# A change to a kernel

A Trainium2 kernel in raw Bass for eight cores. Each change is traced through the code before it is run; then its result is given, and at the end why.

## The inputs

From the reference program:

~~~python
D_MODEL = 1024
BATCH = 4
SEQ = 4096
DEPTH = 2
DEC_BATCH = 128
DEC_SEQ = 4
PAST_LEN = 16384
ATT_HEADS = 8
ATT_KV_HEADS = 2
HEAD_DIM = 64
GROUP = ATT_HEADS // ATT_KV_HEADS
ATT_WIDTH = ATT_HEADS * HEAD_DIM
KV_WIDTH = ATT_KV_HEADS * HEAD_DIM
WINDOW = 128
Q_BLOCK = 128
ROT_DIM = HEAD_DIM // 4
ROPE_THETA = 500000.0
HG_HEADS = 4
HG_DK = 128
HG_DV = 128
HG_KEY_WIDTH = HG_HEADS * HG_DK
HG_VAL_WIDTH = HG_HEADS * HG_DV
HG_CHUNK = 32
MIX_WIDTH = ATT_WIDTH + HG_VAL_WIDTH
IN_WIDTH = ATT_WIDTH + 2 * KV_WIDTH + 2 * HG_KEY_WIDTH + 2 * HG_VAL_WIDTH
D_FF = 4 * D_MODEL
EPS = 1e-6
def setup_inputs(seed: int = 0) -> dict:
    key = jax.random.key(seed)
    ks = jax.random.split(key, 16)
    f32 = jnp.float32
    nrm = lambda k, shape: jax.random.normal(k, shape, dtype=f32)
    return {
        'x_prompt': nrm(ks[0], (BATCH, SEQ, D_MODEL)),
        'x_sample': nrm(ks[1], (DEC_BATCH, DEC_SEQ, D_MODEL)),
        'cache_k': nrm(ks[2], (DEPTH, DEC_BATCH, WINDOW, ATT_KV_HEADS, HEAD_DIM)),
        'cache_v': nrm(ks[3], (DEPTH, DEC_BATCH, WINDOW, ATT_KV_HEADS, HEAD_DIM)),
        'state_hgrn': 0.3 * nrm(ks[4], (DEPTH, DEC_BATCH, HG_HEADS, HG_DK, HG_DV)),
        'attn_norm': 1.0 + 0.02 * nrm(ks[5], (DEPTH, D_MODEL)),
        'w_in': nrm(ks[6], (DEPTH, D_MODEL, IN_WIDTH)) * D_MODEL ** -0.5,
        'att_sinks': 0.5 * nrm(ks[7], (DEPTH, ATT_HEADS)),
        'hgrn_lower_bounds': 0.1 * nrm(ks[8], (DEPTH, HG_KEY_WIDTH)),
        'hgrn_out_norm': 1.0 + 0.02 * nrm(ks[9], (DEPTH, HG_DV)),
        'w_o': nrm(ks[10], (DEPTH, MIX_WIDTH, D_MODEL)) * MIX_WIDTH ** -0.5,
        'mlp_norm': 1.0 + 0.02 * nrm(ks[11], (DEPTH, D_MODEL)),
        'w_up': nrm(ks[12], (DEPTH, D_MODEL, D_FF)) * D_MODEL ** -0.5,
        'w_down': nrm(ks[13], (DEPTH, D_FF, D_MODEL)) * D_FF ** -0.5,
        'final_norm': 1.0 + 0.02 * nrm(ks[14], (D_MODEL,)),
    }
~~~

## The kernel

This version passes the check below. Parts that the changes do not touch are left out, as marked.

~~~python
import numpy as np
from contextlib import ExitStack
import concourse.bass as bass
import concourse.mybir as mybir
from concourse.bass_utils import run_bass_kernel_spmd
F32 = mybir.dt.float32
BF16 = mybir.dt.bfloat16
AF = mybir.ActivationFunctionType
ALU = mybir.AluOpType
AX = mybir.AxisListType
D = 1024
SEQ = 4096
NA = 21
NM = 11
GS = 6
NSMP = 16
PAST = 16384
EPS = 1e-6
# ... lines 19 to 25 stand in the diff
        self.nc = nc
        self.es = es
        self.eng = {'pe': nc.tensor, 'act': nc.scalar, 'dve': nc.vector, 'pool': nc.gpsimd, 'sp': nc.sync}
# ... lines 29 to 31 left out
        self.last_write = {}
# ... lines 33 to 35 left out
    def _wait(self, e, tok):
        key, val = tok
        if self.seen[e].get(key, 0) >= val:
            return
        self.seen[e][key] = val
        self.eng[e].wait_ge(self.semh[key], val)
    def op(self, e, fn, reads=(), writes=(), dma=None):
        deps = []
        for r in reads:
            if r in self.last_write:
                deps.append(self.last_write[r])
        for w in writes:
            rs = self.reads_since.get(w, ())
            if rs:
                deps.extend(rs)
            elif w in self.last_write:
                deps.append(self.last_write[w])
        mx = {}
        for key, val in deps:
            if key == 'pe' and e == 'pe' and dma is None:
                continue
            if val > mx.get(key, 0):
                mx[key] = val
        for key, val in mx.items():
            self._wait(e, (key, val))
        self.nins += 1
        if dma is None:
            self.cnt[e] += 1
            tok = (e, self.cnt[e])
            fn(self.eng[e]).then_inc(self.semh[e], 1)
        else:
            k = 'dma:' + dma
            if k not in self.semh:
                self.semh[k] = self.es.enter_context(self.nc.semaphore('d%d' % len(self.semh)))
            self.dma_cnt[k] = self.dma_cnt.get(k, 0) + 16
            tok = (k, self.dma_cnt[k])
            fn(self.eng[e]).then_inc(self.semh[k], 16)
        for r in reads:
            self.reads_since.setdefault(r, []).append(tok)
        for w in writes:
# ... lines 76 to 81 stand in the diff
        for e in self.ENGS:
            for t in toks:
                self._wait(e, t)
    def emit(self):
        self.barrier()
def bc(ap, axis, shape):
    return ap.unsqueeze(axis).broadcast_to(shape)
def build_program():
    nc = bass.Bass("TRN2", target_bir_lowering=False)
    def din(name, shape, dt=F32):
        return nc.dram_tensor(name, list(shape), dt, kind="ExternalInput").ap()
    def dout(name, shape):
        return nc.dram_tensor(name, list(shape), F32, kind="ExternalOutput").ap()
    def dscr(name, shape):
        return nc.dram_tensor(name, list(shape), F32, kind="Internal").ap()
# ... lines 97 to 99 left out
    ck = din("ck", [2, NSMP, 128, 128])
    cv = din("cv", [2, NSMP, 128, 128])
    st_in = din("st_in", [2, NSMP, 4, 128, 128])
    gains = din("gains", [48, 128])
# ... lines 104 to 113 left out
    c_identb = din("c_identb", [128, 128])
# ... lines 115 to 118 left out
    c_negm = din("c_negm", [128, 3, 128])
    c_mrel = din("c_mrel", [2, 128, 128])
    c_mkd = din("c_mkd", [2, 128, 128])
    c_ma = din("c_ma", [2, 128, 128])
    c_indp = din("c_indp", [128, 16])
    c_inds = din("c_inds", [128, 16])
    c_mc0 = din("c_mc0", [128, 128])
    c_mns = din("c_mns", [128, 128])
# ... lines 127 to 138 left out
    with ExitStack() as es:
# ... lines 140 to 148 left out
        X = [sb("X%d" % i, [128, D]) for i in range(4)]
# ... lines 150 to 156 left out
        negm = sb("negm", [128, 3, 128], BF16)
        mrel = sb("mrel", [128, 2, 128]); mkd = sb("mkd", [128, 2, 128]); ma = sb("ma", [128, 2, 128], BF16)
        indp = sb("indp", [128, 16]); inds = sb("inds", [128, 16])
        mc0 = sb("mc0", [128, 128], BF16); mns = sb("mns", [128, 128], BF16)
# ... lines 161 to 164 left out
        EPS_AP = sb("eps_ap", [128, 1])
        sst_ = sb("sstat", [128, 16])
        ss, rstd, nrstd, dmy = [sst_[:, i:i + 1] for i in range(4)]
# ... lines 168 to 172 left out
        ft = sb("ft", [128, 6 * 512])
        FT = [ft[:, i * 512:(i + 1) * 512] for i in range(6)]
        FK = ['ft%d' % i for i in range(6)]
        qa, e1, qh, fg, kk, cl = FT
        QA, E1, QH, FG, KK, CL = FK
# ... lines 178 to 181 left out
        vaug = [sb("vaug%d" % i, [128, 2, 65], BF16) for i in range(3)]
        pT = [sb("pT%d" % i, [128, 4, 128], BF16) for i in range(2)]
        den = sb("den", [128, 4]); rden = sb("rden", [128, 4])
        mix = sb("mix", [128, D], BF16)
# ... lines 186 to 192 left out
        qeT = tq[:, 0:4, :]; qeTs = tq[:, 4:8, :]; mixT = tq[:]
# ... lines 194 to 197 left out
        S = [sb("S%d" % l, [128, 4, 128]) for l in range(2)]
# ... lines 199 to 202 left out
        FB = [ps("FB0", [128, 512]), ps("FB1", [128, 512])]
        BB = [ps("BB0", [128, 512]), ps("BB1", [128, 512]), ps("BB2", [128, 512])]
        UB = ps("UB", [128, 512])
        DB = [ps("DB0", [128, 512]), ps("DB1", [128, 512])]
        BK = ['BB0', 'BB1', 'BB2']
        P = Prog(nc, es)
# ... lines 209 to 213 left out
        def bfv(bank):
            return bank[:].bitcast(BF16)
        def fb():
            i = nxt('fb')
# ... lines 218 to 225 stand in the diff
                P.op('pool', lambda e: e.dma_start(out=w_o_sb[:, hf * 4:hf * 4 + 4, :], in_=w_o[l][hf * 512:(hf + 1) * 512, :].rearrange("(k p) n -> p k n", p=128)), writes=['w_o%d' % hf], dma='lw_o%d' % hf)
# ... lines 227 to 231 left out
        def load_wd(l, p_, slot):
            wd = ring[slot][1]
            for hf in range(2):
# ... lines 235 to 241 stand in the diff
            P.op('sp', lambda e: e.dma_start(out=t[:], in_=d), writes=[t.name], dma='c%d' % i)
        def load_cs(c0, n):
            P.op('sp', lambda e: e.dma_start(out=cosp[:, 0:n, :], in_=c_cosp[:, c0:c0 + n, :]), writes=['cosp'], dma='l_cos')
            P.op('sp', lambda e: e.dma_start(out=sinp[:, 0:n, :], in_=c_sinp[:, c0:c0 + n, :]), writes=['sinp'], dma='l_sin')
        def load_onb(l):
            P.op('sp', lambda e: e.dma_start(out=onb[:], in_=onorm[l:l + 1, :].partition_broadcast(128)), writes=['onb'], dma='l_onb')
        load_cs(0, NA)
# ... lines 249 to 263 stand in the diff
        P.op('act', lambda e: e.activation(out=lb1[:], in_=lb1[:], func=AF.Exp), reads=['lb1'], writes=['lb1'])
        P.op('dve', lambda e: e.tensor_scalar_add(out=lb1[:], in0=lb1[:], scalar1=1.0), reads=['lb1'], writes=['lb1'])
# ... lines 266 to 284 stand in the diff
            if slot is None:
# ... lines 286 to 288 left out
            def f(e):
                e.activation(out=jk[0:np_], in_=xt.rearrange("p (k t) -> p k t", k=8), func=AF.Square, accum_out=s_[0:np_])
                return e.activation(out=dmy, in_=dmy, func=AF.Copy)
            P.op('act', f, reads=[xkey], writes=jkeys + [sskey, 'dmy'])
            P.op('act', lambda e: e.activation(out=s_[0:np_], in_=s_[0:np_], func=AF.Ln, scale=1.0 / D, bias=EPS_AP[0:np_]), reads=[sskey, 'eps_ap'], writes=[sskey])
# ... lines 294 to 331 left out
        def rotary(src, nh, cos_ap, sin_ap, skey, dst, dkey, perm):
            x1_ = src[:, :, 0:8]; x2_ = src[:, :, 8:16]
            cb = bc(cos_ap, 1, [128, nh, 8]); sn = bc(sin_ap, 1, [128, nh, 8])
# ... lines 335 to 344 left out
        def tr_bf(bank, bkey, srcs, skeys, col0=0):
            def f(e):
                ins = None
                for i, s_ in enumerate(srcs):
                    ins = e.transpose(bfv(bank)[:, col0 + i * 128:col0 + i * 128 + 128], s_, identb[:])
                return ins
            P.op('pe', f, reads=list(skeys) + ['identb'], writes=[bkey])
# ... lines 352 to 361 left out
        def F_tile(t):
            l, sl, par, is_smp, last = t['l'], t['sl'], t['par'], t['smp'], t['last']
# ... lines 364 to 444 left out
        def hg_norm(par):
            po, pk = BB[2], BK[2]
            def fsq(e):
                for h in range(4):
                    e.activation(out=atm[:, h, :], in_=po[:, h * 128:(h + 1) * 128], func=AF.Square, accum_out=sso[:, h:h + 1])
                return e.activation(out=dmy, in_=dmy, func=AF.Copy)
            P.op('act', fsq, reads=[pk], writes=['atm', 'sso', 'dmy'])
            P.op('act', lambda e: e.activation(out=sso[:], in_=sso[:], func=AF.Ln, scale=1.0 / 128.0, bias=EPS_AP[:]), reads=['sso', 'eps_ap'], writes=['sso'])
            P.op('act', lambda e: e.activation(out=rso[:], in_=sso[:], func=AF.Exp, scale=-0.5), reads=['sso'], writes=['rso'])
            def fmx(e):
                ins = None
                for h in range(4):
                    ins = e.scalar_tensor_tensor(out=mix[:, 512 + h * 128:512 + (h + 1) * 128], in0=po[:, h * 128:(h + 1) * 128], scalar=rso[:, h:h + 1],
                                                 in1=gate[par][:, h * 128:(h + 1) * 128], op0=ALU.mult, op1=ALU.mult)
                return ins
# ... lines 460 to 470 stand in the diff
                for hf in range(2):
                    def fw(e):
                        ins = None
                        for kc in range(hf * 4, hf * 4 + 4):
                            ins = e.matmul(bank[:], lhsT=mixT[:, kc, :], rhs=w_o_sb[:, kc, half * 512:(half + 1) * 512], start=(kc == 0), stop=(kc == 7))
# ... lines 476 to 480 left out
            P.op('sp', lambda e: e.dma_start(out=xp[t['g'] * 128:(t['g'] + 1) * 128, :], in_=xt[:]), reads=[xkey], writes=['xp%d' % t['g']], dma='oX%d' % t['xs'])
            ready.add(t['g'])
        def B_tile(t):
# ... lines 484 to 486 left out
            bgc, bgk = bg[par], 'bg%d' % par
            if t['scale_S']:
                P.op('pool', lambda e: e.tensor_scalar(out=S[0][:], in0=S[0][:], scalar1=mB, scalar2=None, op0=ALU.mult), reads=['S0', 'role'], writes=['S0'])
            P.op('pool', lambda e: e.tensor_copy(out=Sp[:], in_=S[0][:]), reads=['S0'], writes=['Sp'])
            tr_bf(BB[0], BK[0], [qe[:, h, :] for h in range(4)], ['qe'])
            P.op('act', lambda e: e.activation(out=qeT.rearrange("p h t -> p (h t)"), in_=bfv(BB[0])[:, 0:512], func=AF.Copy), reads=[BK[0]], writes=['tq0'])
            yield 1
            tr_bf(BB[1], BK[1], [ke[:, h, :] for h in range(4)], ['ke'])
            kev = bfv(BB[1])[:, 0:512].rearrange("p (h c t) -> p h c t", h=4, c=4)
            P.op('dve', lambda e: e.tensor_copy(out=Kc[0], in_=kev[:, :, 0, :]), reads=[BK[1]], writes=['Kc0'])
            for i in range(1, 4):
                c0 = (0, 0, 2, 5)[i]
# ... lines 499 to 506 stand in the diff
                    for i in range(4):
                        ins = e.matmul(BB[0][0:32 * (i + 1), h * 128 + 32 * i:h * 128 + 32 * i + 32], lhsT=Kc[i][:, h, :], rhs=qeT[:, h, 32 * i:32 * i + 32], start=True, stop=True)
                return ins
# ... lines 510 to 515 stand in the diff
                ins = None
                for h in range(4):
                    ins = e.matmul(BB[1][:, h * 128:(h + 1) * 128], lhsT=kd[par][:, h * 128:(h + 1) * 128], rhs=vhc[:, h * 128:(h + 1) * 128], start=True, stop=True)
                return ins
            P.op('pe', fu, reads=['kd%d' % par, vhk], writes=[BK[1]])
            def fupd(e):
                ins = None
                for h in range(4):
                    ins = e.scalar_tensor_tensor(out=S[0][:, h, :], in0=S[0][:, h, :], scalar=bgc[:, h, 13:14], in1=BB[1][:, h * 128:(h + 1) * 128], op0=ALU.mult, op1=ALU.add)
                return ins
            P.op('dve', fupd, reads=['S0', bgk, BK[1]], writes=['S0'])
# ... lines 527 to 542 left out
            for g in range(2):
                for bi, (kp, mk) in enumerate(blocks):
# ... lines 545 to 553 left out
                    def fpv_emit(psi=psi, kp=kp, bi=bi, g=g):
# ... lines 555 to 560 left out
                        P.op('pe', fpv, reads=['pT%d' % psi, 'vaug%d' % kp], writes=[BK[2]])
                        if bi == nb - 1:
                            finish_g(l, g, BB[2], BK[2])
# ... lines 564 to 568 left out
        def fence(a, b):
            P.op('pool', lambda e: e.memset(sst_[:, 10:11], 0.0), reads=[], writes=list(a) + list(b) + ['dmy2'])
        def B_sample(t):
# ... lines 572 to 583 stand in the diff
            P.op('dve', lambda e: e.tensor_copy(out=Kc[3], in_=bfv(BB[1])[:, 0:512].rearrange("p (h t) -> p h t", h=4)), reads=[BK[1]], writes=['Kc3'])
            yield 1
            def fa(e):
                ins = None
                for h in range(4):
                    ins = e.matmul(BB[0][:, h * 128:(h + 1) * 128], lhsT=Kc[3][:, h, :], rhs=qeT[:, h, :], start=True, stop=True)
                return ins
            P.op('pe', fa, reads=['Kc3', 'tq0'], writes=[BK[0]])
            P.op('dve', lambda e: e.tensor_tensor(out=atm[:], in0=BB[0][:].rearrange("p (h t) -> p h t", h=4), in1=bc(ma[:, 1, :], 1, [128, 4, 128]), op=ALU.mult),
                 reads=[BK[0], 'ma'], writes=['atm'])
            def fo(e):
                ins = None
                for h in range(4):
                    ins = e.matmul(BB[2][:, h * 128:(h + 1) * 128], lhsT=atm[:, h, :], rhs=vhc[:, h * 128:(h + 1) * 128], start=(h == 0), stop=False, skip_group_check=True)
                return ins
            P.op('pe', fo, reads=['atm', vhk], writes=[BK[2]])
# ... lines 600 to 606 stand in the diff
                P.op('dve', lambda e: e.memset(pT[i_][:], 0.0), writes=['pT%d' % i_])
            def ld_v(c):
                for g in range(2):
                    P.op('pool', lambda e: e.dma_start(out=vcs[c % 2][:, :, g, 0:64], in_=cv[sl, c * 4:(c + 1) * 4, :, g * 64:(g + 1) * 64].rearrange("j k d -> k j d")),
                         reads=['vcs%d' % (c % 2)] if g else [], writes=['vcs%d' % (c % 2)], dma='l_vc%d_%d' % (c % 2, g))
            def ld_st(j):
                s_ = j % 3
                P.op('sp', lambda e: e.dma_start(out=sst[s_], in_=st_in[sl, j].rearrange("h k v -> k h v")), writes=['sst%d' % s_], dma='l_st%d' % s_)
# ... lines 615 to 617 left out
            ld_st(1)
            yield 1
# ... lines 620 to 626 stand in the diff
                P.op('act', lambda e: e.activation(out=atm[:].rearrange("p h d -> p (h d)"), in_=kd[par][:], func=AF.Copy, scale=inds[:, j:j + 1]), reads=['kd%d' % par, 'inds'], writes=['atm'])
                yield 1
                for g in range(2):
# ... lines 630 to 634 left out
                    P.op('dve', lambda e: e.tensor_tensor(out=psl, in0=psl, in1=bc(mc0[:, j:64:16], 1, [128, 4, 4]), op=ALU.mult), reads=['pT%d' % g, 'mc0'], writes=['pT%d' % g])
# ... lines 636 to 650 left out
                for g in range(2):
                    psl = pT[g][:, :, j:64:16]
                    def fpv(e):
                        ins = None
                        for hh in range(4):
                            ins = e.matmul(BB[g][:, hh * 128:hh * 128 + 65], lhsT=pT[g][:, hh, :], rhs=vcs[c % 2][:, j % 4, g, :], start=(j == 0 and hh == 0), stop=False, skip_group_check=True)
                        return ins
                    P.op('pe', fpv, reads=['pT%d' % g, 'vcs%d' % (c % 2)], writes=[BK[g]])
                    P.op('dve', lambda e: e.memset(psl, 0.0), writes=['pT%d' % g])
                P.op('dve', lambda e: e.tensor_tensor(out=sst[s_], in0=sst[s_], in1=bc(bgc[:, :, j], 2, [128, 4, 128]), op=ALU.mult), reads=['sst%d' % s_, bgk], writes=['sst%d' % s_])
                P.op('dve', lambda e: e.tensor_tensor(out=sst[s_].rearrange("p h d -> p (h d)"), in0=sst[s_].rearrange("p h d -> p (h d)"), in1=bank[:], op=ALU.add), reads=['sst%d' % s_, bkey], writes=['sst%d' % s_])
                P.op('sp', lambda e: e.dma_start(out=ns_s[sl, j].rearrange("h k v -> k h v"), in_=sst[s_]), reads=['sst%d' % s_], dma='o_st%d' % s_)
                if j + 2 < NSMP:
                    ld_st(j + 2)
                if j % 4 == 3 and c + 2 < 4:
                    ld_v(c + 2)
                yield 1
            hg_norm(par)
            for g in range(2):
                bank, bkey = fb()
                P.op('pe', lambda e: e.matmul(bank[:], lhsT=kT[t['kv']][64 * g:64 * g + 64, :], rhs=qTc[64 * g:64 * g + 64, :, :], start=True, stop=True), reads=['kT%d' % t['kv'], qTk], writes=[bkey])
                P.op('act', lambda e: e.activation(out=pT[g][:].rearrange("p h t -> p (h t)"), in_=bank[:], func=AF.Exp, scale=0.125), reads=[bkey], writes=['pT%d' % g])
                P.op('pool', lambda e: e.tensor_tensor(out=pT[g][:], in0=pT[g][:], in1=bc(mns[:], 1, [128, 4, 128]), op=ALU.mult), reads=['pT%d' % g, 'mns'], writes=['pT%d' % g])
            yield 1
            for g in range(2):
                def fpv(e):
                    ins = None
                    for hh in range(4):
                        ins = e.matmul(BB[g][:, hh * 128:hh * 128 + 65], lhsT=pT[g][:, hh, :], rhs=vaug[t['kv']][:, g, :], start=False, stop=True, skip_group_check=True)
# ... lines 680 to 685 left out
        def K_tile(t):
# ... lines 687 to 695 left out
            if i == NA - 1:
# ... lines 697 to 704 left out
                tr_bf(bank, bkey, [kab[:]], ['kab'])
                P.op('act', lambda e: e.activation(out=kT[t['kv']][:], in_=bfv(bank)[:, 0:128], func=AF.Copy), reads=[bkey], writes=['kT%d' % t['kv']])
# ... lines 707 to 713 left out
            P.op('act', lambda e: e.activation(out=vh[par][:], in_=bank[:], func=AF.Copy, scale=rs), reads=[bkey, rk], writes=['vh%d' % par])
            lb_ops(kkp, KKp, fgp, FGp, e1p, E1p, False)
# ... lines 716 to 721 stand in the diff
                for h in range(4):
                    ins = e.matmul(BB[2][:, h * 16:h * 16 + 16], lhsT=fgp[:, h * 128:(h + 1) * 128], rhs=indp[:], start=True, stop=True)
                return ins
            P.op('pe', fbg, reads=[FGp, 'indp'], writes=[BK[2]])
            P.op('act', lambda e: e.activation(out=e1p, in_=BB[par][:], func=AF.Exp), reads=[BK[par]], writes=[E1p])
            P.op('act', lambda e: e.activation(out=bg[par][:], in_=BB[2][:, 0:64].rearrange("p (h c) -> p h c", h=4), func=AF.Exp), reads=[BK[2]], writes=['bg%d' % par])
            P.op('pool', lambda e: e.tensor_tensor(out=kd[par][:], in0=kkp, in1=e1p, op=ALU.mult), reads=[KKp, E1p], writes=['kd%d' % par])
# ... lines 729 to 744 left out
        tiles = []
# ... lines 746 to 764 left out
        for i in range(NA):
            add('T', kv=kvn(), l=0, part=0, i=i, ci=i, par=flip(), pmask=None if i == 0 else 1)
        add('S', kv=kv_[0], l=0, part=0, smp=True, sl=0, par=par_[0], i=NA)
        for i in range(NM):
            add('T', kv=kvn(), l=1, part=1, i=i, ci=i, par=flip(), pmask=2 if i == 0 else 1, scale_S=(i == 0), last=(i == NM - 1))
        for i in range(NA):
            add('K', kv=(kv_[0] + 1) % 3, l=2, part=2, i=i, par=i % 2)
        for i in range(NM):
            add('T', kv=kvn(), l=2, part=3, i=i, ci=i, par=flip(), last=(i == NM - 1))
        add('S', kv=kv_[0], l=2, part=3, smp=True, sl=1, par=par_[0], i=NM)
# ... lines 775 to 781 stand in the diff
        def can_load(t):
            if t['part'] in (0,):
                return True
            if t['part'] == 1:
                return ('x1', t['i']) in stored
            if t['part'] == 2:
                return ('x1', t['i']) in stored
            if t['smp']:
                return ('x1', NA) in stored
            return ('x2', t['i']) in stored
        def load_x(t):
            xs, i = t['xs'], t['i']
            xt, xkey = X[xs], 'X%d' % xs
            dm = 'lX%d' % xs
# ... lines 796 to 801 stand in the diff
                if t['k'] > 0:
                    ld(xt[:], xkey, x_a[i * 128:(i + 1) * 128, :], dm)
            elif t['part'] == 1:
                ld(xt[:], xkey, x_m[i * 128:(i + 1) * 128, :], dm)
                ld(X[3][:], 'X3', x1[i * 128:(i + 1) * 128, :], 'lX3', ['x1_%d' % i])
                P.op('dve', lambda e: e.scalar_tensor_tensor(out=xt[:], in0=X[3][:], scalar=mA, in1=xt[:], op0=ALU.mult, op1=ALU.add), reads=['X3', 'role', xkey], writes=[xkey])
            elif t['part'] == 2:
                ld(xt[:], xkey, x1[i * 128:(i + 1) * 128, :], dm, ['x1_%d' % i])
            else:
                ld(xt[:], xkey, x2[i * 128:(i + 1) * 128, :], dm, ['x2_%d' % i])
                if NM + i < NA:
                    ld(X[3][:], 'X3', x1[(NM + i) * 128:(NM + i + 1) * 128, :], 'lX3', ['x1_%d' % (NM + i)])
                P.op('pool', lambda e: e.tensor_scalar(out=xt[:], in0=xt[:], scalar1=mB, scalar2=None, op0=ALU.mult), reads=['role', xkey], writes=[xkey])
                if NM + i < NA:
                    P.op('dve', lambda e: e.scalar_tensor_tensor(out=xt[:], in0=X[3][:], scalar=mA, in1=xt[:], op0=ALU.mult, op1=ALU.add), reads=['X3', 'role', xkey], writes=[xkey])
        BLOCKED = 'blocked'
        loaded = set()
        def want_x(k):
# ... lines 820 to 825 stand in the diff
                while k not in loaded:
                    want_x(k)
                    if k not in loaded:
                        yield BLOCKED
                t = tiles[k]
                if k > 0 and tiles[k - 1]['part'] != t['part']:
                    if t['part'] == 1:
                        load_cs(NA, NM)
                    elif t['part'] == 2:
                        load_cs(NA + NM, NM)
                        P.op('sp', lambda e: e.dma_start(out=cosp[:, NM, :], in_=c_cosp[:, NA - 1, :]), writes=['cosp'], dma='l_cos2')
                        P.op('sp', lambda e: e.dma_start(out=sinp[:, NM, :], in_=c_sinp[:, NA - 1, :]), writes=['sinp'], dma='l_sin2')
                    if t['part'] in (1, 3):
                        load_onb(t['l'])
                if t['smp']:
                    P.op('sp', lambda e: e.dma_start(out=nk_s[t['sl'], :, 0:124, :], in_=ck[t['sl'], :, 4:128, :]), dma='o_ckc')
                    P.op('sp', lambda e: e.dma_start(out=nv_s[t['sl'], :, 0:124, :], in_=cv[t['sl'], :, 4:128, :]), dma='o_cvc')
            def Fg(k):
                yield from start_F(k)
                want_x(k + 1)
                yield from F_tile(tiles[k])
            def switch_w(k):
                if k + 1 < n and tiles[k + 1]['l'] != tiles[k]['l']:
                    load_w_in(tiles[k + 1]['l'], (3, 4, 1, 0, 2, 5) if tiles[k + 1]['kind'] == 'K' else range(6))
# ... lines 850 to 859 stand in the diff
                    kk_ = k
                    while True:
                        if kk_ < n and tiles[kk_]['kind'] == 'K' and (not ks or (len(ks) < 2 and ks[0][1] >= 5)):
                            while kk_ not in loaded:
                                want_x(kk_)
                                if kk_ not in loaded:
                                    yield BLOCKED
                            if kk_ == k:
                                yield from start_F(k)
                            want_x(kk_ + 1)
# ... lines 870 to 873 left out
                        for g_ in list(ks):
                            try:
                                next(g_[0])
                                g_[1] += 1
                                yield
                            except StopIteration:
                                ks.remove(g_)
                    k = kk_
                    kvc = tiles[k]['kv']
                    pv_, kq_ = (kvc + 2) % 3, (kvc + 1) % 3
                    for (a, b_, ka_, kb_) in [(S[0][:].rearrange("p h d -> p (h d)"), S[1][:].rearrange("p h d -> p (h d)"), 'S0', 'S1'),
                                              (kT[pv_][:], kT[kq_][:], 'kT%d' % pv_, 'kT%d' % kq_),
# ... lines 886 to 895 stand in the diff
                    for _ in gb:
                        yield
# ... lines 898 to 903 stand in the diff
                f_done = False
                for nf in gb:
                    yield
                    for _ in range(nf or 0):
                        if f_done:
                            break
                        try:
                            r = next(gf)
                            yield r
                        except StopIteration:
# ... lines 914 to 956 left out
        def mlp():
            for gi, grp in enumerate(GROUPS):
# ... lines 959 to 963 left out
                for p_ in range(NPASS + 1):
                    for ci, ch in enumerate(chunks):
                        if p_ == NPASS and ci > 0:
                            break
                        ups, downs = [], []
                        if p_ == 0:
                            for slot in ch:
                                t = grp[slot]
                                while t['g'] not in ready:
                                    yield BLOCKED
                                if (gi, slot) not in done_pro:
                                    while slot in wait_fin:
# ... lines 976 to 986 stand in the diff
                            c0 = ch[0] * 128
                            ntok = sum(rows(grp[s_]) for s_ in ch)
                            ui = nxt('u')
                            hk = ['hm%d' % s_ for s_ in ch]
                            for fc in range(4):
                                def up(fc=fc, slot_w=slot_w, ui=ui, c0=c0, ntok=ntok, hk=hk):
# ... lines 993 to 1034 left out
                        iu = idn = 0
                        while iu < nu or idn < nd:
# ... lines 1037 to 1048 stand in the diff
                                ng, np2 = nq // NPASS, nq % NPASS
                                if ng < len(GROUPS):
                                    load_wd(GROUPS[ng][0]['l'], np2, nq % 2)
                        prev = (ch, slot_w, ui, p_, gi) if p_ < NPASS else None
# ... lines 1053 to 1058 left out
        def try_pro(gi, slot):
            if gi + 1 >= len(GROUPS) or slot >= len(GROUPS[gi + 1]):
                return
            t = GROUPS[gi + 1][slot]
# ... lines 1063 to 1065 left out
            done_pro.add((gi + 1, slot))
            later(4, ld)
            later(9, st)
            wait_pro.add((gi + 1, slot))
# ... lines 1070 to 1104 stand in the diff
    return nc
def _consts(role):
    c = {}
    c['c_identf'] = np.eye(128, dtype=np.float32)
    c['c_identb'] = np.eye(128, dtype=np.float32)
# ... lines 1110 to 1113 left out
    mid = list(range(NM)) if role == 0 else list(range(NA, 32))
    order = list(range(NA)) + mid + ([min(NM + i, 31) for i in range(NM)] if role == 0 else mid)
# ... lines 1116 to 1157 left out
    mns = (same_s & (tt[:, None] <= tt[None, :])).astype(np.float32)
# ... lines 1159 to 1161 left out
def kernel(x_prompt, x_sample, cache_k, cache_v, state_hgrn, attn_norm, w_in, att_sinks,
# ... lines 1163 to 1172 left out
    for role in range(2):
        ls = [0, 1 - role, 1]
        gains = np.concatenate([attn_norm[ls].reshape(24, 128), mlp_norm[ls].reshape(24, 128)], axis=0)
# ... lines 1176 to 1185 left out
    for c in range(8):
        sl = slice(c * NSMP, (c + 1) * NSMP)
# ... lines 1188 to 1208 left out
~~~

## The check

Each version is built for the chip and then run in the instruction-level simulator with its race detector on. The run must end, and the outputs must be finite and agree with the reference within bounds. A version can fail by a data race, a semaphore race, a deadlock, NaN or inf, wrong values, a read of memory that it has not written, or a refusal by the build. The simulator fills memory that was never written with NaN and refuses most reads of bytes that still belong to an earlier tile.

## Change 1, to the kernel above

~~~diff
--- before.py
+++ after.py
@@ -19,7 +19,6 @@
 INW = 2816
 DFF = 4096
 NPASS = 8
-MIX_RATE = 1.1
 class Prog:
     ENGS = ('pe', 'act', 'dve', 'pool', 'sp')
     def __init__(self, nc, es):
@@ -76,6 +75,10 @@
             self.last_write[w] = tok
             self.reads_since[w] = []
         return tok
+    def wait_for(self, e, keys):
+        for r in keys:
+            if r in self.last_write:
+                self._wait(e, self.last_write[r])
     def barrier(self, skip=()):
         toks = [(k, v) for k, v in self.dma_cnt.items() if not any(k.startswith('dma:' + s) for s in skip)] + \
                [(k, self.cnt[k]) for k in self.ENGS if self.cnt[k]]
@@ -218,8 +221,11 @@
             return FB[i], 'FB%d' % i
         WGRP = [(0, 512), (512, 768), (768, 1280), (1280, 1792), (1792, 2304), (2304, 2816)]
         def load_w_in(l, order=range(6)):
-            for gi in order:
+            order = list(order)
+            for n_, gi in enumerate(order):
                 c0, c1 = WGRP[gi]
+                if n_ >= 2:
+                    P.wait_for('pool', ['w_in_g%d' % order[n_ - 2]])
                 P.op('pool', lambda e: e.dma_start(out=w_in_sb[:, :, c0:c1], in_=w_in[l][:, c0:c1].rearrange("(k p) n -> p k n", p=128)), writes=['w_in_g%d' % gi], dma='lw_in%d' % gi)
         def load_w_o(l):
             for hf in range(2):
@@ -235,7 +241,18 @@
                 P.op('pool', lambda e: e.dma_start(out=wd[:, hf * 2:hf * 2 + 2, :], in_=w_dn[l][p_ * 512 + hf * 256: p_ * 512 + (hf + 1) * 256, :].rearrange("(k p) n -> p k n", p=128)),
                      writes=['wd%d_%d' % (slot, hf)], dma='lrd%d_%d' % (slot, hf))
         P.op('sp', lambda e: e.dma_start(out=X[0][:], in_=x_a[0:128, :]), writes=['X0'], dma='lX0')
+        P.op('pool', lambda e: e.dma_start(out=identb[:], in_=c_identb), writes=['identb'], dma='cb0')
+        P.op('pool', lambda e: e.memset(dmy, 0.0), writes=['dmy'])
+        P.op('pool', lambda e: e.memset(EPS_AP[:], EPS), writes=['eps_ap'])
+        P.op('pool', lambda e: e.dma_start(out=negm[:], in_=c_negm), writes=['negm'], dma='cb1')
+        P.op('pool', lambda e: e.dma_start(out=ma[:], in_=c_ma.rearrange("a p n -> p a n")), writes=['ma'], dma='cb9')
+        for i in range(3):
+            P.op('pool', lambda e: e.memset(vaug[i][:], 1.0), writes=['vaug%d' % i])
+        for l in range(2):
+            P.op('pool', lambda e: e.memset(S[l][:], 0.0), writes=['S%d' % l])
         load_w_in(0)
+        gstage = ft[0:48, 1024:1152]
+        P.op('sp', lambda e: e.dma_start(out=gstage, in_=gains), writes=[QH], dma='c19')
         cl_list = [(identf, c_identf), (coss, c_coss), (sins, c_sins),
                    (indp, c_indp), (inds, c_inds), (role, c_role)]
         for i, (t, d) in enumerate(cl_list):
@@ -249,15 +266,9 @@
         load_onb(0)
         P.op('sp', lambda e: e.dma_start(out=mrel[:], in_=c_mrel.rearrange("a p n -> p a n")), writes=['mrel'], dma='c20')
         P.op('sp', lambda e: e.dma_start(out=mkd[:], in_=c_mkd.rearrange("a p n -> p a n")), writes=['mkd'], dma='c21')
-        cb_list = [(identb, c_identb), (negm, c_negm), (mc0, c_mc0), (mns, c_mns)]
-        for i, (t, d) in enumerate(cb_list):
-            P.op('pool', lambda e: e.dma_start(out=t[:], in_=d), writes=[t.name], dma='cb%d' % i)
-        P.op('pool', lambda e: e.dma_start(out=ma[:], in_=c_ma.rearrange("a p n -> p a n")), writes=['ma'], dma='cb9')
         P.op('sp', lambda e: e.dma_start(out=esink[:].rearrange("p l h -> p (l h)"), in_=sinks.rearrange("l h -> (l h)").unsqueeze(0).partition_broadcast(128)), writes=['esink'], dma='c11')
-        gstage = ft[0:48, 1024:1152]
         lbr = ft[:, 0:1024].rearrange("p (l c) -> p l c", l=2)
         P.op('sp', lambda e: e.dma_start(out=ft[:, 0:1024], in_=lbraw.rearrange("l c -> (l c)").unsqueeze(0).partition_broadcast(128)), writes=[QA, E1], dma='c12')
-        P.op('sp', lambda e: e.dma_start(out=gstage, in_=gains), writes=[QH], dma='c19')
         P.op('sp', lambda e: e.dma_start(out=fing[:], in_=fin_g.partition_broadcast(128)), writes=['fing'], dma='c10')
         P.op('act', lambda e: e.activation(out=esink[:], in_=esink[:], func=AF.Exp), reads=['esink'], writes=['esink'])
         P.op('dve', lambda e: e.tensor_tensor(out=lb1[:], in0=lbr[:, 0, :], in1=lbr[:, 1, :], op=ALU.subtract), reads=[QA, E1], writes=['lb1'])
@@ -266,19 +277,18 @@
         P.op('dve', lambda e: e.reciprocal(out=lb1[:], in_=lb1[:]), reads=['lb1'], writes=['lb1'])
         P.op('pe', lambda e: e.transpose(FB[0][:, 0:48], gstage, identf[0:48, 0:48]), reads=[QH, 'identf'], writes=['FB0'])
         P.op('dve', lambda e: e.tensor_copy(out=gT[:], in_=FB[0][:, 0:48]), reads=['FB0'], writes=['gT'])
-        P.op('pool', lambda e: e.memset(dmy, 0.0), writes=['dmy'])
-        P.op('pool', lambda e: e.memset(EPS_AP[:], EPS), writes=['eps_ap'])
-        for i in range(3):
-            P.op('pool', lambda e: e.memset(vaug[i][:], 1.0), writes=['vaug%d' % i])
-        for l in range(2):
-            P.op('pool', lambda e: e.memset(S[l][:], 0.0), writes=['S%d' % l])
         for i, b in enumerate(BB):
             P.op('dve', lambda e: e.memset(b[:], 0.0), writes=[BK[i]])
+        P.wait_for('pool', ['w_in_g4'])
         load_w_o(0)
+        P.wait_for('pool', ['w_in_g5'])
         load_wu(0, 0, 0)
         load_wd(0, 0, 0)
+        P.wait_for('pool', ['w_o1'])
         load_wu(0, 1, 1)
         load_wd(0, 1, 1)
+        for i, (t, d) in enumerate([(mc0, c_mc0), (mns, c_mns)]):
+            P.op('pool', lambda e: e.dma_start(out=t[:], in_=d), writes=[t.name], dma='cb%d' % (i + 2))
         mA, mB = role[:, 0:1], role[:, 1:2]
         def stats(xt, xkey, out_r, out_key, np_, neg=None, sq=None, sskey='ss', ssap=None, slot=None):
             s_ = ss if ssap is None else ssap
@@ -460,11 +470,12 @@
             P.op('dve', fmx, reads=[pk, 'rso', 'gate%d' % par], writes=['mixh'])
         def out_proj(t):
             xt, xkey = X[t['xs']], 'X%d' % t['xs']
+            tr_bf(BB[1], BK[1], [mix[:, i * 128:(i + 1) * 128] for i in range(4, 8)], ['mixh'])
+            P.op('dve', lambda e: e.tensor_copy(out=mixT[:, 4:8, :].rearrange("p k t -> p (k t)"), in_=bfv(BB[1])[:, 0:512]), reads=[BK[1]], writes=['tq1'])
+            yield 1
             tr_bf(BB[0], BK[0], [mix[:, i * 128:(i + 1) * 128] for i in range(4)], ['mixa'])
             P.op('act', lambda e: e.activation(out=mixT[:, 0:4, :].rearrange("p k t -> p (k t)"), in_=bfv(BB[0])[:, 0:512], func=AF.Copy), reads=[BK[0]], writes=['tq0'])
             yield 1
-            tr_bf(BB[1], BK[1], [mix[:, i * 128:(i + 1) * 128] for i in range(4, 8)], ['mixh'])
-            P.op('dve', lambda e: e.tensor_copy(out=mixT[:, 4:8, :].rearrange("p k t -> p (k t)"), in_=bfv(BB[1])[:, 0:512]), reads=[BK[1]], writes=['tq1'])
             yield 1
             for half in range(2):
                 bank, bkey = (BB[2], BK[2]) if half == 0 else (BB[0], BK[0])
@@ -499,8 +510,7 @@
                 P.op('dve', lambda e: e.tensor_tensor(out=Kc[i].rearrange("p h (c t) -> p h c t", t=32), in0=kev[:, :, 0:i + 1, :],
                                                       in1=bc(bgc[:, :, c0:c0 + i + 1], 3, [128, 4, i + 1, 32]), op=ALU.mult), reads=[BK[1], bgk], writes=['Kc%d' % i])
             yield 1
-            P.op('dve', lambda e: e.tensor_tensor(out=qeTs.rearrange("p h (c t) -> p h c t", c=4), in0=qeT.rearrange("p h (c t) -> p h c t", c=4),
-                                                  in1=bc(bgc[:, :, 9:13], 3, [128, 4, 4, 32]), op=ALU.mult), reads=['tq0', bgk], writes=['tq1'])
+            yield 1
             def fa(e):
                 ins = None
                 for h in range(4):
@@ -510,6 +520,8 @@
             P.op('pe', fa, reads=['Kc0', 'Kc1', 'Kc2', 'Kc3', 'tq0'], writes=[BK[0]])
             P.op('dve', lambda e: e.tensor_tensor(out=atm[:], in0=BB[0][:].rearrange("p (h t) -> p h t", h=4), in1=bc(ma[:, 0, :], 1, [128, 4, 128]), op=ALU.mult),
                  reads=[BK[0], 'ma'], writes=['atm'])
+            P.op('dve', lambda e: e.tensor_tensor(out=qeTs.rearrange("p h (c t) -> p h c t", c=4), in0=qeT.rearrange("p h (c t) -> p h c t", c=4),
+                                                  in1=bc(bgc[:, :, 9:13], 3, [128, 4, 4, 32]), op=ALU.mult), reads=['tq0', bgk], writes=['tq1'])
             yield 1
             vhc, vhk = vh[par], 'vh%d' % par
             def fu(e):
@@ -572,12 +584,12 @@
             l, sl, par = t['l'], t['sl'], t['par']
             bgc, bgk, vhc, vhk = bg[par], 'bg%d' % par, vh[par], 'vh%d' % par
             qTc, qTk = qT[par], 'qT%d' % par
-            kcsA = ft[:, 0:1024].bitcast(BF16).rearrange("p (j d) -> p j d", j=NSMP)
+            kcsA = X[3][:].bitcast(BF16).rearrange("p (j d) -> p j d", j=NSMP)
             sst = [FT[2 + i].rearrange("p (h d) -> p h d", h=4) for i in range(3)]
             sbf = [cl[:, i * 256:(i + 1) * 256].bitcast(BF16).rearrange("p (h d) -> p h d", h=4) for i in range(2)]
             vcs = [KC[:, i * 520:(i + 1) * 520].rearrange("p (j g d) -> p j g d", j=4, g=2) for i in range(2)]
             qeTm = [Sp[:, :, i * 64:(i + 1) * 64] for i in range(2)]
-            SK = ['sst0', 'sst1', 'sst2', 'sbf0', 'sbf1', 'kcsA', 'vcs0', 'vcs1', 'qeTm0', 'qeTm1']
+            SK = ['sst0', 'sst1', 'sst2', 'sbf0', 'sbf1', 'vcs0', 'vcs1', 'qeTm0', 'qeTm1']
             tr_bf(BB[0], BK[0], [qe[:, h, :] for h in range(4)], ['qe'])
             P.op('act', lambda e: e.activation(out=qeT.rearrange("p h t -> p (h t)"), in_=bfv(BB[0])[:, 0:512], func=AF.Copy), reads=[BK[0]], writes=['tq0'])
             tr_bf(BB[1], BK[1], [ke[:, h, :] for h in range(4)], ['ke'])
@@ -600,7 +612,6 @@
             yield 1
             FTS = FK + ['Kc0', 'Kc1', 'Kc2', 'Kc3', 'Sp']
             fence(FTS, SK)
-            P.op('pool', lambda e: e.dma_start(out=kcsA, in_=ck[sl].rearrange("j k d -> k j d")), writes=['kcsA'], dma='l_kc')
             P.op('pool', lambda e: e.memset(KC[:, 0:1040], 1.0), writes=['vcs0', 'vcs1'])
             P.op('dve', lambda e: e.memset(Sp[:], 0.0), writes=['qeTm0', 'qeTm1'])
             for i_ in range(2):
@@ -620,7 +631,7 @@
             for j in range(NSMP):
                 c, s_, q_ = j // 4, j % 3, j % 2
                 bank, bkey = fb()
-                tr_bf(bank, bkey, [kcsA[:, j, :]], ['kcsA'])
+                tr_bf(bank, bkey, [kcsA[:, j, :]], ['X3'])
                 P.op('act', lambda e: e.activation(out=kcT[q_], in_=bfv(bank)[:, 0:128], func=AF.Copy), reads=[bkey], writes=[KCT[q_]])
                 P.op('dve', lambda e: e.tensor_copy(out=sbf[q_], in_=sst[s_]), reads=['sst%d' % s_], writes=['sbf%d' % q_])
                 P.op('dve', lambda e: e.tensor_copy(out=qeTm[q_][:, :, j:64:16], in_=qeT[:, :, j:64:16]), reads=['tq0'], writes=['qeTm%d' % q_])
@@ -716,6 +727,7 @@
             yield
             P.op('act', lambda e: e.activation(out=fgp, in_=fgp, func=AF.Ln), reads=[FGp], writes=[FGp])
             yield
+            yield
             P.op('pe', lambda e: e.matmul(BB[par][:], lhsT=mkd[:, 0, :], rhs=fgp, start=True, stop=True), reads=['mkd', FGp], writes=[BK[par]])
             def fbg(e):
                 ins = None
@@ -775,7 +787,7 @@
         GROUPS = []
         gtile = [t for t in tiles if t['kind'] != 'K']
         o = 0
-        for n in (4, 6, 6, 6, 6, 5, 6, 6):
+        for n in (2, 3, 5, 6, 6, 6, 5, 6, 6):
             GROUPS.append(gtile[o:o + n])
             o += n
         assert o == len(gtile)
@@ -796,6 +808,7 @@
             def ld(dst, key, src, dma, rk=()):
                 P.op('sp', lambda e: e.dma_start(out=dst, in_=src), reads=list(rk), writes=[key], dma=dma)
             if t['smp']:
+                P.op('pool', lambda e: e.dma_start(out=X[3][:].bitcast(BF16).rearrange("p (j d) -> p j d", j=NSMP), in_=ck[t['sl']].rearrange("j k d -> k j d")), writes=['X3'], dma='l_kc')
                 P.op('dve', lambda e: e.memset(xt[64:128, :], 0.0), writes=[xkey])
                 ld(xt[0:64, :], xkey, x_smp if t['part'] == 0 else x1[NA * 128:NA * 128 + 64, :], dm, [] if t['part'] == 0 else ['x1_%d' % NA])
             elif t['part'] == 0:
@@ -820,6 +833,9 @@
             if k < len(tiles) and k not in loaded and can_load(tiles[k]):
                 loaded.add(k)
                 load_x(tiles[k])
+        RATE = {0: 0.62, 1: 0.6, 3: 0.8, 4: 0.45}
+        RATE_K, RATE_S, RATE_F = 0.85, 1.8, 1.8
+        rate = [0.0]
         def mixer():
             n = len(tiles)
             def start_F(k):
@@ -850,10 +866,12 @@
             def switch_o(k):
                 if k + 1 < n and tiles[k + 1]['l'] != tiles[k]['l']:
                     load_w_o(tiles[k + 1]['l'])
+            rate[0] = 0.0
             yield from Fg(0)
             k = 0
             while k < n:
                 t = tiles[k]
+                rate[0] = RATE_K if t['kind'] == 'K' else RATE_S if t['smp'] else RATE[4 if t['part'] == 3 and t['i'] > 5 else t['part']]
                 nx = tiles[k + 1] if k + 1 < n else None
                 if t['kind'] == 'K':
                     ks = []
@@ -886,10 +904,13 @@
                                               (vaug[pv_][:].rearrange("p h d -> p (h d)"), vaug[kq_][:].rearrange("p h d -> p (h d)"), 'vaug%d' % pv_, 'vaug%d' % kq_)]:
                         P.op('dve', lambda e: e.tensor_scalar_mul(out=a, in0=a, scalar1=mA), reads=[ka_, 'role'], writes=[ka_])
                         P.op('dve', lambda e: e.scalar_tensor_tensor(out=a, in0=b_, scalar=mB, in1=a, op0=ALU.mult, op1=ALU.add), reads=[ka_, kb_, 'role'], writes=[ka_])
+                    rate[0] = RATE_F
                     yield from Fg(k)
                     continue
                 gb = B_sample(t) if t['smp'] else B_tile(t)
                 alone = t['smp'] or nx is None or nx['kind'] == 'K' or nx['l'] != t['l']
+                if alone and not t['smp']:
+                    rate[0] = RATE_S
                 if k + 1 < n:
                     switch_w(k)
                 if alone:
@@ -898,6 +919,7 @@
                     switch_o(k)
                     k += 1
                     if nx is not None and nx['kind'] != 'K':
+                        rate[0] = RATE_F
                         yield from Fg(k)
                     continue
                 gf = Fg(k + 1)
@@ -976,11 +998,11 @@
                                         later_q.pop(0)[1]()
                                     for f_ in prologue(t, slot):
                                         f_()
-                                        yield
+                                        yield 0.5
                                     done_pro.add((gi, slot))
                             while any((gi, slot) in wait_pro for slot in ch):
                                 later_q.pop(0)[1]()
-                                yield
+                                yield 0.5
                         if p_ < NPASS:
                             q = state['q']
                             slot_w = q % 2
@@ -1037,12 +1059,14 @@
                             if iu < nu and (idn >= nd or iu * max(nd, 1) <= idn * nu):
                                 ups[iu]()
                                 iu += 1
+                                us = 1.4 * ntok / 384
                             else:
                                 downs[idn]()
                                 idn += 1
+                                us = 0.9
                             state['blk'] += 1
                             run_later()
-                            yield
+                            yield us
                         if p_ < NPASS and ci == 0:
                             nq = state['q'] + 1
                             if nq >= 2:
@@ -1070,35 +1094,32 @@
             later(10, lambda: (tr(), wait_pro.discard((gi + 1, slot))))
         gm, gl_ = mixer(), mlp()
         m_on = l_on = True
-        acc = 0.0
+        debt = 0.0
         stall = 0
-        RATIO = MIX_RATE
         while m_on or l_on:
             moved = False
-            if l_on:
-                try:
-                    r = next(gl_)
-                    if r != BLOCKED:
-                        moved = True
-                        acc += RATIO
-                    else:
-                        acc = max(acc, 1.0)
-                except StopIteration:
-                    l_on = False
-            if not l_on:
-                acc = 1.0
-            while acc >= 1.0 and m_on:
-                acc -= 1.0
+            if m_on:
                 try:
                     r = next(gm)
                     if r == BLOCKED:
-                        acc = min(acc, 0.0)
-                        break
-                    moved = True
+                        debt = max(debt, 0.1)
+                    else:
+                        moved = True
+                        debt += rate[0]
                 except StopIteration:
                     m_on = False
             if not m_on:
-                acc = 0.0
+                debt = 1.0
+            while debt > 0 and l_on:
+                try:
+                    r = next(gl_)
+                    if r == BLOCKED:
+                        debt = 0.0
+                        break
+                    moved = True
+                    debt -= r
+                except StopIteration:
+                    l_on = False
             stall = 0 if moved else stall + 1
             assert stall < 50
         P.emit()
~~~

### Trace

1. The diff, hunk by hunk.
 - `MIX_RATE` goes and `wait_for(e, keys)` is added: a wait on a key's last write, with no instruction.
 - `load_w_in` throttles the pool queue, two groups deep.
 - The start-up loads `identb`, `negm`, `ma` and the memsets of `dmy`, `eps_ap`, `vaug`, `S` move ahead of `load_w_in(0)`. `gstage` moves up. `mc0` and `mns` move to the end of the pool list, with waits before `load_w_o`, `load_wu`, `load_wd`.
 - `out_proj` does the `mixh` half (BB1, tq1) before the `mixa` half (BB0, tq0).
 - `B_tile` writes `qeTs` (tq1) after the `atm` product.
 - `B_sample`: `kcsA` moves from `ft[:, 0:1024]` to `X[3]`, its key becomes `'X3'`, and its DMA moves to `load_x`.
 - `K_tile` gains a yield.
 - `GROUPS` becomes (2, 3, 5, 6, 6, 6, 5, 6, 6).
 - Emission is paced by `rate`, `debt` and yielded costs.

2. `wait_for`: can it hang or race? It waits for a token already recorded in `last_write`, so the incrementing instruction was emitted earlier. `load_w_in` at n_=2 waits for `order[0]`, and at n_=5 for `order[3]`; both are already issued. The Trainium skill's page on DMA says only the full count means that all data landed, and the tokens are the full counts. No cycle follows.

3. Start-up moves. `identb` keeps the key `'identb'`, which `tr_bf` reads. `dmy` and `EPS_AP` are written under `'dmy'` and `'eps_ap'` before their readers. The new names `cb2`, `cb3` for `mc0` and `mns` do not clash with `cb0`, `cb1`, `cb9`. `gstage` writes QH by `c19` and its reader, the transpose, has `reads=[QH, 'identf']`. Each moved load still precedes its first printed reader in program order.

4. `out_proj`. The first transpose reads `'mixh'` into BB1, and the copy writes tq1. The tracker makes the DVE write wait for earlier readers of tq1, and the transpose wait for earlier readers of BB1. The second half does the same for tq0 and BB0. The output matmul's reads stand on omitted lines, but both halves are emitted before it.

5. `B_tile`. `qeTs` reads `'tq0'` and the gains and writes `'tq1'`, now after `fa`, which uses `qeT` and not `qeTs`. It is still emitted before the following `yield 1`; the consumer of `qeTs` is on omitted lines, and no printed line reads it earlier.

6. `GROUPS`. 2+3+5+6+6+6+5+6+6 = 45, and the old list 4+6+6+6+6+5+6+6 = 45, so the assert holds. The layer borders also hold: 2+3+5+6+6 = 22 tiles for part 0 (21 plus the sample), 6+5 = 11 for part 1, 6+6 = 12 for part 3.

7. Driver. Each printed MLP yield now gives `BLOCKED`, `0.5` or `us`. `us` is set in both branches, and `ntok` is used only when an up block exists, hence after its assignment. Bare yields on omitted lines cannot be checked. A blocked MLP sets `debt = 0.0` and breaks; a blocked mixer lifts `debt` to at least 0.1, so the other side always gets a turn.

8. `kcsA` in `X[3]`: does the size fit? 1024 × 4 bytes = 4096 bytes per partition, and 16 × 128 × 2 = 4096. The DMA casts fp32 to bf16 and is issued from the pool queue, where the skill places casts. Legal.

9. Who else writes `X[3]`? `load_x` for part 1 has `ld(X[3][:], 'X3', x1[i * 128:(i + 1) * 128, :], 'lX3', ['x1_%d' % i])`, and part 3 has a like line while `NM + i < NA`. So the question is whether such a load is emitted between the cache load and `B_sample`.

10. Run the indices. Part 0 tiles are k=0..20, the first sample is k=21, and part 1 tile 0 is k=22. `Fg(20)` runs `want_x(21)`: `load_x` emits `l_kc` into `X[3]`, writes `'X3'`. Then at k=20 `alone` is false (the tile is not a sample, the next kind is 'S', same l), so `gf = Fg(21)` is interleaved with `B_tile(20)`. `Fg(21)` runs `start_F(21)` and then `want_x(22)`, before `F_tile(21)`.

11. `want_x` has only `if k < len(tiles) and k not in loaded and can_load(tiles[k])`. For k=22, `can_load` returns `('x1', 0) in stored`. Is tile 0 of x1 stored by then? Group 0 now has two tiles. With 128 tokens in each of two chunks, eight up blocks at 1.4·128/384 ≈ 0.47 and about four downs at 0.9 make roughly 7.3 per pass, about 59 over 8 passes. Each mixer step adds 0.62, so about 95 steps suffice. Between tile 2 and the start of `Fg(21)` there are some 18 tiles, and `B_tile` and F yield many times per tile; even ten steps per tile give about 112. The rest of group 0's store lines is omitted, but nothing printed would hold it until tile 21. The load is emitted.

12. So emission order is `l_kc` → `'X3'`, then `lX3` (x1 rows 0 to 127, fp32) → `'X3'`, then the DVE `scalar_tensor_tensor` reading `X[3]`, and only later, in `B_sample(21)`, `tr_bf(bank, bkey, [kcsA[:, j, :]], ['X3'])`. Is this a race? No: `op` makes `lX3` wait on the last write of `'X3'`, and the transpose waits on `lX3`. Everything is ordered, but the cache keys are gone. The bytes are written, so it is not an unwritten read either.

13. What do the transposes read? The fp32 words of x1, viewed as bf16. Each word's upper half is a plausible bf16; the lower half is the low 16 mantissa bits, effectively arbitrary. A bf16 with exponent 0xFF has chance 1/256. The tile holds 128 × 1024 = 131072 low halves, so about 512 are NaN or inf, and many others are as large as 1e30. These pass by `kcT` into the score matmuls; Exp of NaN is NaN, and Exp of huge scores is inf. Multiplying by the `mc0` mask does not remove a NaN, and `fpv` spreads it into the sample's attention.

14. The second sample, k last: `Fg` of part 3 tile i=10 emits its cache load. Tile i=10 has NM+i = 21, not below 21, so it does not touch `X[3]`; there is no later tile to prefetch. That one is intact. The old code loaded `kcsA` in `B_sample`, after the prefetch, into ft, and so did not have this collision.

15. Forecast. The fault is deterministic and ordered: the prefetch of tile 22 replaces the first sample's cached keys in `X[3]` before they are read. No race or cycle was found on the printed lines. Since half of the misread bf16 words are arbitrary bits, NaN or inf should surface during the sample's attention, before any comparison of finite values. The residual doubt is whether the omitted pacing delays the store of x1 tile 0.

Verdict before the run: it produces NaN or inf (chance of passing: 6 in 100).

### Result

The version produced NaN or inf.

~~~text
NonfiniteError: FB0 has 35 nan elements, 0.213623046875%
~~~

## Trying a fix

Steps 10 to 13 found it. FB0 is a bank `fb()` gives the cache transposes; 35 of 16384 elements is 0.213623046875%, one 128 x 128 bf16 tile, near step 13's expected 32. The repair must issue `l_kc` after `want_x(22)`: the start of `B_sample` is behind it and still ahead of the fence.

~~~diff
--- before.py
+++ after.py
@@ -591,4 +591,5 @@
             qeTm = [Sp[:, :, i * 64:(i + 1) * 64] for i in range(2)]
             SK = ['sst0', 'sst1', 'sst2', 'sbf0', 'sbf1', 'vcs0', 'vcs1', 'qeTm0', 'qeTm1']
+            P.op('pool', lambda e: e.dma_start(out=kcsA, in_=ck[sl].rearrange("j k d -> k j d")), writes=['X3'], dma='l_kc')
             tr_bf(BB[0], BK[0], [qe[:, h, :] for h in range(4)], ['qe'])
             P.op('act', lambda e: e.activation(out=qeT.rearrange("p h t -> p (h t)"), in_=bfv(BB[0])[:, 0:512], func=AF.Copy), reads=[BK[0]], writes=['tq0'])
@@ -809,5 +810,4 @@
                 P.op('sp', lambda e: e.dma_start(out=dst, in_=src), reads=list(rk), writes=[key], dma=dma)
             if t['smp']:
-                P.op('pool', lambda e: e.dma_start(out=X[3][:].bitcast(BF16).rearrange("p (j d) -> p j d", j=NSMP), in_=ck[t['sl']].rearrange("j k d -> k j d")), writes=['X3'], dma='l_kc')
                 P.op('dve', lambda e: e.memset(xt[64:128, :], 0.0), writes=[xkey])
                 ld(xt[0:64, :], xkey, x_smp if t['part'] == 0 else x1[NA * 128:NA * 128 + 64, :], dm, [] if t['part'] == 0 else ['x1_%d' % NA])
~~~

The load now follows the prefetch of tile 22 and waits for the DVE read of 'X3'. A sample runs alone in the mixer, and `want_x(23)` comes only in `Fg(22)`, so the keys stay until the last transpose. No buffer or semaphore is added, and every wait names an earlier instruction. The risk is another use of `X[3]` on left-out lines, or a second fault that the NaN hid; both seem less likely than a pass. Chance of passing: 87 in 100.

The patched version passed the check.

The run confirms that the keys survive once `l_kc` follows `want_x(22)`; the patched version was not run on a chip. It cures the fault and gives up the load's overlap with `F_tile(21)`. By the printed lines, issuing it in `Fg` after `want_x(k + 1)` would keep that; this was not run. The try's "must" is too strict: holding back the load of tile 22 until the sample's last key transpose would also keep the keys. The cause's "step 13's expected 32" is inexact: step 13 gives about 512 for the whole buffer, hence 32 for each of sixteen tiles.

## Why change 1 failed

The deciding rule comes from the code: `op` orders accesses to the key `'X3'` as they are emitted, and cannot see that the contents were still needed. Before the change `kcsA` lay in `ft`, under its own key, and was loaded inside `B_sample`. By the code a chip would read the same wrong bytes (not run).

The trace in hindsight. Steps 10 to 13 decided it.

Step 3 is false in "The new names `cb2`, `cb3`": the old `enumerate(cb_list)` already gave `mc0` and `mns` those names. Step 15's "should surface during the sample's attention" holds: it was caught in the bank of a key transpose, before the scores that step 13 follows it into.

Step 11 rested on left-out lines: "about four downs" and "ten steps per tile" were guesses. The results settle its doubt: x1 tile 0 was stored in time.

To carry over. When a buffer is moved into storage that a prefetch also fills, follow emission order from its load to its last read, and check that no other write of that storage is emitted between; a dependency tracker keyed by name orders such an overwrite without preventing it.
